# Norm, two kinds of attention, output mix and product-key experts

A Trainium2 kernel in raw Bass, and a series of changes to it. Each change is traced through the code, then its result is given.

Five engine programs run side by side in one block and are ordered only by semaphores. The first phase takes eight 128-row tiles of x and 16 meta rows through two halves of `xt`: act sums squares, dve scales, pe transposes and projects, and pool and act keep the results. A loop over four head pairs then passes each unit through pe scores, dve `magnitude` and `softplus`, act `logs` and `weights`, and pe sums, with `az` in two halves, four score banks and four `sp` slots. The last loop runs over eight token tiles: pool gathers 128 expert rows per token through a ring of `NB` = 8 slots, and dve, act and pe consume them in 64 groups of two. The window-attention and routing steps of the next tile are placed in numbered slots of that loop.

## The inputs

The reference program's inputs, by name, type and shape:

~~~text
x: float32 [1, 1024, 1024]
meta_tokens: float32 [16, 1024]
ln_mix: float32 [1, 1024]
w_in: float32 [1, 1024, 2304]
sb_out_norm: float32 [1, 512]
swa_out_norm: float32 [1, 512]
sinks: float32 [1, 8]
w_out: float32 [1, 1024, 1024]
ln_ffn: float32 [1, 1024]
peer_query: float32 [1, 1024, 1024]
peer_sub_keys: float32 [1, 8, 2, 128, 64]
expert_u: float32 [1, 16384, 1024]
expert_v: float32 [1, 16384, 1024]
final_norm: float32 [1024]
~~~

## The kernel

This version passes the check below. Parts that the changes do not touch are left out, as marked.

~~~python
from contextlib import ExitStack
import numpy as np
import concourse.bass as bass
from concourse import mybir
F32 = mybir.dt.float32
U32 = mybir.dt.uint32
ALU = mybir.AluOpType
ACT = mybir.ActivationFunctionType
AX = mybir.AxisListType
P = 128
D = 1024
SEQ = 1024
META = 16
HD = 64
HEADS = 8
PAIRS = HEADS // 2
DC = D // P
NT = SEQ // P
L = SEQ + META
QKW = 3 * P
VW = HEADS * HD + P
CHUNK = 64
WIN = META + 3 * CHUNK
PREV = META + CHUNK
KCOLS = META + CHUNK + SEQ
EPS = 1e-6
QSCALE = HD ** -0.5
NKEYS = 128
NEXP = NKEYS * NKEYS
TOPK = 16
PH = 8
K = PH * TOPK
NEG = -1e30
NB = 8
GRP = 2
NG = K // GRP
SEGS = []
# ... lines 38 to 42 left out
NC = _at
UNITS = []
# ... lines 45 to 50 left out
NU = len(UNITS)
NADD = sum(u[0] < NT for u in UNITS)
SPANS = ((0, 512), (512, 512), (SEQ, META))
KEY_BANKS = (2, 3, 6, 7)
AHEAD = 2
ZB = 4
assert NU % ZB == 0 and NU % 2 == 0
SPB = 4
C_ID, C_TRI, C_ONES, C_M01, C_MNEG, C_PERM = (P * i for i in range(6))
C_IOTA = 6 * P
C_WM = C_IOTA + NC
C_GAIN = C_WM + 2 * WIN
C_LNM = C_GAIN + 8
C_ALL = C_LNM + DC
class Own:
    def __init__(self, engine, semaphore):
        self.engine, self.semaphore, self.n = engine, semaphore, 0
    def link(self, instruction):
        self.n += 1
        instruction.then_inc(self.semaphore, 1)
        self.engine.wait_ge(self.semaphore, self.n)
    def settle(self):
        if self.n:
            self.engine.wait_ge(self.semaphore, self.n)
            self.engine.sem_clear(self.semaphore)
            self.n = 0
def block_program(nc, x, meta, w_pair, w_v, w_kb, consts, rope_cs, w_out, sinks, ln_ffn, fnorm,
                  w_query, keys_t, experts, out):
    with ExitStack() as ctx:
        def sb(name, words):
            return ctx.enter_context(nc.sbuf_tensor(name, [P, words], F32))
        def sem(name):
            return ctx.enter_context(nc.semaphore(name))
        def scratch(name, shape):
            return nc.dram_tensor(name, shape, F32, kind="Internal").ap()
        def parts(region, sizes):
            at, views = 0, []
            for words in sizes:
                views.append(region[:, at:at + words])
                at += words
            return views
        def grid(view, a):
            return view.rearrange("p (a n) -> p a n", a=a)
        ps = ctx.enter_context(nc.psum_tensor("ps", [P, 8, 512], F32))
# ... lines 95 to 156 left out
        mx, nmx, se, rs, rden = (small[:, 4 + 8 * i:12 + 8 * i] for i in range(5))
        r2 = small[:, 44:46]
        r3 = small[:, 46:48]
        r4 = small[:, 48:50]
        gsum = small[:, 50:58]
        onecol = small[:, 58:59]
        epscol = small[:, 59:60]
        newton = small[:, 60:64]
        qb_dram = scratch("qb_dram", [P, PAIRS, SEQ])
        kb_dram = scratch("kb_dram", [P, KCOLS])
        vb_dram = scratch("vb_dram", [CHUNK + SEQ, P])
        oa_dram = scratch("oa_dram", [P, PAIRS, SEQ])
        consts_in, wv_in, wkb_in = sem("consts_in"), sem("wv_in"), sem("wkb_in")
        x_in = [sem("x_in0"), sem("x_in1")]
        squared, scaled, turned, xT_ready = sem("squared"), sem("scaled"), sem("turned"), sem("xT_ready")
        xT_kept, v_summed, v_kept = sem("xT_kept"), sem("v_summed"), sem("v_kept")
        zeroed, k_summed, k_kept, k_turned, k_roped = (
            sem("zeroed"), sem("k_summed"), sem("k_kept"), sem("k_turned"), sem("k_roped"))
        side_out = sem("side_out")
        wpair_in, proj_summed, proj_kept, q_turned, q_roped = (
            sem("wpair_in"), sem("proj_summed"), sem("proj_kept"), sem("q_turned"), sem("q_roped"))
        vpair_ready, qb_out, qb_free, oa_out, oT_free, oT_ready = (
            sem("vpair_ready"), sem("qb_out"), sem("qb_free"), sem("oa_out"), sem("oT_free"),
            sem("oT_ready"))
        z_ready, abs_ready, log_ready, sp_ready, tri_done, acc_ready, w_ready, w_used = (
            sem("z_ready"), sem("abs_ready"), sem("log_ready"), sem("sp_ready"), sem("tri_done"),
            sem("acc_ready"), sem("w_ready"), sem("w_used"))
        eps_set = sem("eps_set")
        wout_in, wq_in = sem("wout_in"), sem("wq_in")
        wout_scaled = sem("wout_scaled")
        tile_in, score_done, max_ready, exp_ready, p_ready = (
            sem("tile_in"), sem("score_done"), sem("max_ready"), sem("exp_ready"), sem("p_ready"))
        pt_done, pt_kept_a, pt_kept_v, ob_done, ob_ready, ssq_done, r2_ready = (
            sem("pt_done"), sem("pt_kept_a"), sem("pt_kept_v"), sem("ob_done"), sem("ob_ready"),
            sem("ssq_done"), sem("r2_ready"))
        mix_done, h2_ready, h2_squared, hn_ready = (
            sem("mix_done"), sem("h2_ready"), sem("h2_squared"), sem("hn_ready"))
        hnT_done, hnT_kept, qT_done, qT_kept, key_done, key_kept = (
            sem("hnT_done"), sem("hnT_kept"), sem("qT_done"), sem("qT_kept"), sem("key_done"),
            sem("key_kept"))
        gate_in, gate_exp, routed = sem("gate_in"), sem("gate_exp"), sem("routed")
        rows_in = [sem(f"rows_in{i}") for i in range(NB)]
        idx_ready, dotted, gelu_ready, diag_ready, rows_used = (
            sem("idx_ready"), sem("dotted"), sem("gelu_ready"), sem("diag_ready"), sem("rows_used"))
        h2_copied, h2_free, h3_ready, h3_squared, out_ready, out_done = (
            sem("h2_copied"), sem("h2_free"), sem("h3_ready"), sem("h3_squared"), sem("out_ready"),
            sem("out_done"))
        passed = {}
        for name in ("pe", "act", "dve", "pool", "sp"):
            passed[name] = sem("passed_" + name)
        act_own, dve_own = sem("act_own"), sem("dve_own")
        def gate(eng, name, semaphore, value):
            eng.wait_ge(semaphore, value)
            eng.sem_inc(passed[name], 1)
        N_CONST = 5
        block = ctx.enter_context(nc.Block())
        @block.sync
        def _(sp_eng):
            e = sp_eng
            e.dma_start(cst[:, :], consts).then_inc(consts_in, 16)
            e.dma_start(xt[:, 0, :], x[0:P, :]).then_inc(x_in[0], 16)
            e.dma_start(xt[:, 1, :], x[P:2 * P, :]).then_inc(x_in[1], 16)
            e.dma_start(wv[:, :, :], w_v).then_inc(wv_in, 16)
            e.dma_start(wkb[:, :, :], w_kb).then_inc(wkb_in, 16)
            e.dma_start(r_wq[:, DC * VW:DC * VW + 2 * L], rope_cs).then_inc(wkb_in, 16)
            e.dma_start(sinkb[:, :], sinks.partition_broadcast(P)).then_inc(consts_in, 16)
            e.dma_start(lnb[:, :], ln_ffn.partition_broadcast(P)).then_inc(consts_in, 16)
            e.dma_start(fnb[:, :], fnorm.partition_broadcast(P)).then_inc(consts_in, 16)
            e.dma_start(keysT[:, :, :], keys_t).then_inc(consts_in, 16)
            e.dma_start(wpair[:, :, :], w_pair[0]).then_inc(wpair_in, 16)
            with nc.sync.Fori(1, NT // 2) as m:
                for u in range(2):
                    e.wait_ge(turned, 2 * m + u - 1)
                    e.dma_start(xt[:, u, :], x[bass.ds((2 * m + u) * P, P), :]).then_inc(x_in[u], 16)
            e.wait_ge(turned, NT - 1)
            e.dma_start(xt[0:META, 0, :], meta).then_inc(x_in[0], 16)
            e.wait_ge(zeroed, 1)
            e.dma_start(vb_dram[0:CHUNK, :], oT[0:CHUNK, 0:P]).then_inc(side_out, 16)
            e.dma_start(kb_dram[:, META:META + CHUNK], oT[:, 0:CHUNK]).then_inc(side_out, 16)
            e.wait_ge(v_kept, NT + 1 + AHEAD)
            e.dma_start(vb_dram[CHUNK:CHUNK + SEQ, :].rearrange("(n p) c -> p n c", p=P),
                        vall[:, 0:NT, HEADS * HD:VW]).then_inc(side_out, 16)
            e.dma_start(vprev[0:META, :], vall[0:META, NT, HEADS * HD:VW]).then_inc(side_out, 16)
            e.wait_ge(k_roped, 3)
            e.dma_start(kb_dram[:, META + CHUNK:KCOLS], ropx[:, 0:SEQ]).then_inc(side_out, 16)
            e.dma_start(kbcur[:, 0:META], ropx[:, SEQ:L]).then_inc(side_out, 16)
            e.wait_ge(side_out, 16 * 6)
            e.sem_inc(qb_free, 1)
            e.sem_inc(oT_free, 1)
            def pair_moves(hp, more):
                if more:
# ... lines 248 to 253 left out
                e.wait_ge(qb_out, 16 * hp + 16)
                e.sem_inc(qb_free, 1)
                e.wait_ge(oT_ready, hp + 1 + 1)
                e.dma_start(oa_dram[:, bass.ds(hp, 1), :], oT.rearrange("p (a n) -> p a n", a=1)
# ... lines 258 to 263 left out
            def load_tile(t):
                cols = bass.ds(t * P, P)
                e.dma_start(qb[:, :, :], qb_dram[:, :, cols]).then_inc(tile_in, 16)
                e.dma_start(kbcur[:, META:WIN], kb_dram[:, bass.ds(t * P + META, 3 * CHUNK)]).then_inc(tile_in, 16)
                e.dma_start(vprev[META:PREV, :], vb_dram[bass.ds(t * P, CHUNK), :]).then_inc(tile_in, 16)
                e.dma_start(vown[:, :], vb_dram[bass.ds(t * P + CHUNK, P), :]).then_inc(tile_in, 16)
                e.dma_start(oa[:, :, :], oa_dram[:, :, cols]).then_inc(tile_in, 16)
                e.dma_start(hs[:, :], x[cols, :]).then_inc(tile_in, 16)
# ... lines 272 to 276 left out
            def block_moves(b, more):
                if more:
                    e.wait_ge(h2_copied, b + 1)
                    load_tile(b + 1)
                e.wait_ge(out_ready, b + 1)
                e.dma_start(out[bass.ds(b * P, P), :], h2cur[:, :]).then_inc(out_done, 16)
                e.wait_ge(out_done, 16 * b + 16)
                e.sem_inc(h2_free, 1)
# ... lines 285 to 289 left out
        def _(pool):
            g = nc.gpsimd
            pool.sem_inc(xT_kept, AHEAD)
            g.memset(oT[:, 0:P], 0.0).then_inc(zeroed, 1)
            def keep_xT(n, u, rows):
                gate(pool, "pool", xT_ready, n + 1 + AHEAD)
                g.tensor_copy(xnT[:, :, bass.ds(n * P, rows)], xTc[:, u, :, 0:rows]).then_inc(xT_kept, 1)
            with g.Fori(0, NT // 2) as m:
                for u in range(2):
                    keep_xT(2 * m + u, u, P)
            keep_xT(NT, 0, META)
            with g.Fori(0, PAIRS) as hp:
                gate(pool, "pool", proj_summed, 7 * hp + 1)
                pool.wait_ge(v_kept, NT + 1 + AHEAD)
                g.tensor_copy(vpair[:, 0:NT, :], vall[:, 0:NT, bass.ds(hp * P, P)])
                g.tensor_copy(vpair[0:META, NT, :], vall[0:META, NT, bass.ds(hp * P, P)]
                              ).then_inc(vpair_ready, 1)
                for u, (j, t0, w, h) in enumerate(UNITS[:NADD]):
                    gate(pool, "pool", tri_done, NU * hp + u + 1)
                    own = P if t0 == P * j else 0
                    if own:
                        i = g.tensor_copy(acc[:, h, t0:t0 + P], sp[:, u % SPB, 0:P])
                    if w > own:
                        i = g.tensor_tensor(acc[:, h, t0 + own:t0 + w], acc[:, h, t0 + own:t0 + w],
                                            sp[:, u % SPB, own:w], ALU.add)
                    i.then_inc(acc_ready, 1)
            with g.Fori(0, NT) as b:
                for k in range(K):
                    if k % (K // 2) == 0:
                        gate(pool, "pool", idx_ready, 2 * b + k // (K // 2) + 1)
                    gate(pool, "pool", rows_used, K * b + k + 1)
                    g.indirect_dma_start(uv[:, k % NB, :], None, experts,
                                         bass.IndirectOffsetOnAxis(idxcur_u[:, k:k + 1], 0)
                                         ).then_inc(rows_in[k % NB], 16)
        @block.scalar
        def _(act):
            a = nc.scalar
            own = Own(act, act_own)
            link = own.link
            act.sem_inc(v_kept, AHEAD)
            act.sem_inc(w_ready, ZB)
            act.wait_ge(consts_in, 16 * N_CONST)
            def rsqrt_mean(r, sums, n):
                link(a.activation(r, sums, ACT.Ln, scale=1.0 / n, bias=epscol[0:r.shape[0], :]))
                return a.activation(r, r, ACT.Exp, scale=-0.5)
            act.wait_ge(eps_set, 1)
            def front(n, u, rows, m):
                act.wait_ge(x_in[u], 16 * m + 16)
                link(a.activation((hncur, h2cur)[u][0:rows, :], xt[0:rows, u, :], ACT.Square,
                                  accum_out=nssq[0:rows, u:u + 1]))
                rsqrt_mean(nr[0:rows, u:u + 1], nssq[0:rows, u:u + 1], D).then_inc(squared, 1)
            def back(n, u, rows):
                act.wait_ge(v_summed, n + 1 + AHEAD)
                a.activation(vall[0:rows, bass.ds(n, 1), 0:512], ps[0:rows, 4 + 2 * u:5 + 2 * u, :], ACT.Copy)
                a.activation(vall[0:rows, bass.ds(n, 1), 512:VW], ps[0:rows, 5 + 2 * u:6 + 2 * u, 0:P], ACT.Copy
                             ).then_inc(v_kept, 1)
            front(0, 0, P, 0)
            own.settle()
            with a.Fori(0, NT // 2 - 1) as m:
                front(2 * m + 1, 1, P, m)
                back(2 * m, 0, P)
                front(2 * m + 2, 0, P, m + 1)
                back(2 * m + 1, 1, P)
                own.settle()
            front(NT - 1, 1, P, NT // 2 - 1)
            back(NT - 2, 0, P)
            front(NT, 0, META, NT // 2)
            back(NT - 1, 1, P)
            back(NT, 0, META)
            for i, (c0, w) in enumerate(SPANS):
                act.wait_ge(k_summed, i + 1)
                a.activation(ropx[:, c0:c0 + w], ps[:, i, 0:w], ACT.Copy).then_inc(k_kept, 1)
            kept = ([(qpair, c0, w, QSCALE) for c0, w in SPANS[:2]] + [(kpair, c0, w, 1.0) for c0, w in SPANS]
                    + [(ropx, c0, w, QSCALE) for c0, w in SPANS[:2]])
            own.settle()
            with a.Fori(0, PAIRS) as hp:
                for i, (dst, c0, w, s) in enumerate(kept):
                    if i == 5:
                        gate(act, "act", qb_free, hp + 1)
                    act.wait_ge(proj_summed, 7 * hp + i + 1)
                    a.activation(dst[:, c0:c0 + w], ps[:, 4 + i % 2, 0:w], ACT.Copy, scale=s).then_inc(proj_kept, 1)
                def logs(u):
                    j, t0, w, h = UNITS[u]
                    r = P if j < NT else META
                    act.wait_ge(abs_ready, NU * hp + u + 1)
                    link(a.activation(az[0:r, u % 2, 0:w], az[0:r, u % 2, 0:w], ACT.Exp, scale=-1.0))
                    a.activation(az[0:r, u % 2, 0:w], az[0:r, u % 2, 0:w], ACT.Ln, bias=1.0).then_inc(log_ready, 1)
                def weights(u):
                    j, t0, w, h = UNITS[u]
                    r = P if j < NT else META
                    gate(act, "act", w_used, NU * hp + u + 1)
                    act.wait_ge(tri_done, NU * hp + u + 1)
                    a.activation(wb[0:r, u % 2, 0:w], ps[0:r, u % ZB, 0:w], ACT.Exp).then_inc(w_ready, 1)
                for u in range(NU + 2):
                    if u < NU:
                        logs(u)
                    if u >= 2:
                        weights(u - 2)
                own.settle()
            def tile_step(step, t):
                if step == "exp":
                    act.wait_ge(max_ready, t + 1)
                    for h in range(HEADS):
                        a.activation(ssb[:, h, :], ssb[:, h, :], ACT.Exp, bias=nmx[:, h:h + 1],
                                     accum_out=rs[:, h:h + 1])
                    a.activation(se, se, ACT.Exp).then_inc(exp_ready, 1)
                elif step == "pT":
                    for i in range(2):
                        act.wait_ge(pt_done, 4 * t + i + 1)
                        last = a.activation(pT[0:PREV, 0, 4 * i:4 * i + 4, :],
                                            grid(ps[0:PREV, 2 + i, :], 4), ACT.Copy)
                    last.then_inc(pt_kept_a, 1)
                elif step == "ob":
                    act.wait_ge(tile_in, 96 * t + 96)
                    a.activation(sq[:, 0:4, :], oa[:, :, :], ACT.Square)
                    act.wait_ge(ob_done, t + 1)
                    a.activation(sq[:, 4:8, :], grid(ps[:, 6, :], 4), ACT.Square)
                    a.activation(ob[:, :, :], grid(ps[:, 6, :], 4), ACT.Copy).then_inc(ob_ready, 1)
                elif step == "h2sq":
                    act.wait_ge(h2_ready, t + 1)
                    link(a.activation(hnn[:, :], hs[:, :], ACT.Square, accum_out=r3[:, 0:1]))
                    rsqrt_mean(r3[:, 1:2], r3[:, 0:1], D).then_inc(h2_squared, 1)
                elif step == "r2":
                    act.wait_ge(ssq_done, t + 1)
                    rsqrt_mean(r2, ps[:, 7, 0:2], HEADS * HD).then_inc(r2_ready, 1)
                elif step == "hnT":
                    for i in range(2):
                        act.wait_ge(hnT_done, 2 * t + i + 1)
                        a.activation(hnT[:, 4 * i:4 * i + 4, :], grid(ps[:, 2 + i, :], 4), ACT.Copy
                                     ).then_inc(hnT_kept, 1)
                elif step == "qT":
                    for i in range(2):
                        act.wait_ge(qT_done, PH * t + 4 * i + 4)
                        a.activation(qT[:, 4 * i:4 * i + 4, :], grid(ps[:, 4 + i, :], 4), ACT.Copy
                                     ).then_inc(qT_kept, 1)
                elif step == "keys":
                    for i, bank in enumerate(KEY_BANKS):
                        act.wait_ge(key_done, 4 * t + i + 1)
                        a.activation(s_all[:, 4 * i:4 * i + 4, :], grid(ps[:, bank, :], 4), ACT.Copy
                                     ).then_inc(key_kept, 1)
                elif step == "gexp":
                    act.wait_ge(gate_in, t + 1)
                    a.activation(gn, gn, ACT.Exp).then_inc(gate_exp, 1)
            at = {8: "exp", 11: "pT", 14: "ob", 16: "r2", 21: "h2sq", 24: "hnT", 33: "qT", 35: "keys", 55: "gexp"}
            for step in at.values():
                tile_step(step, 0)
                if step == "ob":
                    act.wait_ge(wout_in, 16)
                    for c in range(2 * PAIRS):
                        last = a.activation(wout[:, c, :], wout[:, c, :], ACT.Copy, scale=mixgain[:, c:c + 1])
                    last.then_inc(wout_scaled, 1)
            def experts_of(b, more):
                for n in range(NG):
                    act.wait_ge(dotted, K * b + GRP * (n + 1))
                    a.activation(gel[:, GRP * n:GRP * n + GRP], actv[:, GRP * n:GRP * n + GRP], ACT.Gelu
                                 ).then_inc(gelu_ready, 1)
                    if more and n in at:
                        tile_step(at[n], b + 1)
                act.wait_ge(h3_ready, b + 1 + 1)
                link(a.activation(hncur[:, :], h2cur[:, :], ACT.Square, accum_out=r4[:, 0:1]))
                rsqrt_mean(r4[:, 1:2], r4[:, 0:1], D).then_inc(h3_squared, 1)
# ... lines 451 to 455 left out
        @block.vector
        def _(dve):
            v = nc.vector
            own = Own(dve, dve_own)
            link = own.link
            dve.sem_inc(xT_ready, AHEAD)
            dve.sem_inc(q_roped, AHEAD)
            dve.sem_inc(oT_ready, 1)
            dve.sem_inc(routed, 1)
            dve.sem_inc(h3_ready, 1)
            v.memset(onecol, 1.0)
            v.memset(epscol, EPS).then_inc(eps_set, 1)
            dve.wait_ge(consts_in, 16 * N_CONST)
            def polish(r, sums, n):
                rows, w = r.shape
                m, q = (newton[0:rows, w * i:w * i + w] for i in range(2))
                v.tensor_scalar(m, sums, 1.0 / n, EPS, ALU.mult, ALU.add)
                link(v.tensor_tensor(q, r, r, ALU.mult))
                link(v.tensor_tensor(q, q, m, ALU.mult))
                link(v.tensor_scalar(q, q, -0.5, 1.5, ALU.mult, ALU.add))
                link(v.tensor_tensor(r, r, q, ALU.mult))
            def front(n, u, rows):
                dve.wait_ge(squared, n + 1)
                polish(nr[0:rows, u:u + 1], nssq[0:rows, u:u + 1], D)
                v.tensor_scalar(xt[0:rows, u, :], xt[0:rows, u, :], nr[0:rows, u:u + 1], None, ALU.mult
                                ).then_inc(scaled, 1)
            def back(n, u, rows):
                dve.wait_ge(xT_kept, n + 1)
                dve.wait_ge(v_summed, n + 1)
                dve.wait_ge(turned, n + 1)
                for c in range(0, DC, 4):
                    last = v.tensor_tensor(
                        xTc[:, u, c:c + 4, 0:rows], grid(ps[:, 2 * u + c // 4, :], 4)[:, :, 0:rows],
                        lnmix[:, c:c + 4].unsqueeze(2).to_broadcast([P, 4, rows]), ALU.mult)
                last.then_inc(xT_ready, 1)
            front(0, 0, P)
            own.settle()
            with v.Fori(0, NT // 2 - 1) as m:
                front(2 * m + 1, 1, P)
                back(2 * m, 0, P)
                front(2 * m + 2, 0, P)
                back(2 * m + 1, 1, P)
                own.settle()
            front(NT - 1, 1, P)
            back(NT - 2, 0, P)
            front(NT, 0, META)
            back(NT - 1, 1, P)
            back(NT, 0, META)
            def rotate(bank, c0, w):
                cols = slice(c0, c0 + w)
                v.tensor_tensor(ropt[:, cols], ps[:, bank, 0:w], sin[:, cols], ALU.mult)
                link(v.tensor_tensor(ropx[:, cols], ropx[:, cols], cos[:, cols], ALU.mult))
                return v.tensor_tensor(ropx[:, cols], ropx[:, cols], ropt[:, cols], ALU.add)
            for i, (c0, w) in enumerate(SPANS):
                dve.wait_ge(k_turned, i + 1)
                rotate(3 + i, c0, w).then_inc(k_roped, 1)
            own.settle()
            with v.Fori(0, PAIRS) as hp:
                for i, (c0, w) in enumerate(SPANS[:2]):
                    dve.wait_ge(q_turned, 2 * hp + i + 1)
                    rotate(4 + i, c0, w).then_inc(q_roped, 1)
                def magnitude(u):
                    j, t0, w, h = UNITS[u]
                    r = P if j < NT else META
                    if u >= 2:
                        dve.wait_ge(sp_ready, NU * hp + u - 1)
                    dve.wait_ge(z_ready, NU * hp + u + 1)
                    v.tensor_scalar(az[0:r, u % 2, 0:w].bitcast(U32), ps[0:r, u % ZB, 0:w].bitcast(U32),
                                    0x7FFFFFFF, None, ALU.bitwise_and).then_inc(abs_ready, 1)
                def softplus(u):
                    j, t0, w, h = UNITS[u]
                    r = P if j < NT else META
                    if u >= SPB:
                        dve.wait_ge(acc_ready, NADD * hp + min(u - SPB + 1, NADD))
                    dve.wait_ge(log_ready, NU * hp + u + 1)
                    i = v.scalar_tensor_tensor(out=sp[0:r, u % SPB, 0:w], in0=ps[0:r, u % ZB, 0:w], scalar=0.0,
                                               in1=az[0:r, u % 2, 0:w], op0=ALU.max, op1=ALU.add)
                    if t0 == P * j:
                        link(i)
                        i = v.tensor_tensor(sp[:, u % SPB, 0:P], sp[:, u % SPB, 0:P], mask01, ALU.mult)
                    i.then_inc(sp_ready, 1)
                for u in range(NU + 1):
                    if u < NU:
                        magnitude(u)
                    if u >= 1:
                        softplus(u - 1)
                dve.wait_ge(oT_free, hp + 1)
                dve.wait_ge(w_used, NU * hp + NU + AHEAD)
                v.tensor_copy(grid(oT, 2), ps[:, 6:8, :]).then_inc(oT_ready, 1)
                own.settle()
            def top16(values, places, scores, rest, rows):
                for row in rows:
                    last = v.max(values[:, row, 0:8], scores[:, row, :])
# ... lines 549 to 559 left out
            def tile_step(step, t):
# ... lines 561 to 597 left out
                elif step == "cands":
# ... lines 599 to 606 left out
                    link(last)
                elif step == "gate":
                    v.tensor_tensor(gn3, tops[:, :, :], tops[:, :, 0:1].to_broadcast([P, PH, TOPK]),
                                    ALU.subtract).then_inc(gate_in, 1)
# ... lines 611 to 618 left out
                elif step[0] == "top":
                    if step[1] == 0:
                        gate(dve, "dve", key_kept, 4 * t + 4)
                    top16(topv, topi, s_all, s_tmp, (2 * step[1], 2 * step[1] + 1))
                elif step[0] == "pick":
                    h = step[1]
                    top16(tops, pos, cs, cs2, (h,))
                    link(v.tensor_copy(posf[:, h, :], pos[:, h, :]))
                    link(v.tensor_tensor(eq[:, :, :], posf[:, h, :].unsqueeze(2).to_broadcast([P, TOPK, NC]),
                                         iota.unsqueeze(1).to_broadcast([P, TOPK, NC]), ALU.is_equal))
                    link(v.tensor_tensor(eq[:, :, :], eq[:, :, :],
                                         ci[:, h, :].unsqueeze(1).to_broadcast([P, TOPK, NC]), ALU.mult))
                    link(v.tensor_reduce(idxf3[:, h, :], eq[:, :, :], AX.X, ALU.add))
            at = {7: "mask", 9: "norm", 12: "pT", 17: "r2", 20: "h2", 22: "hn", 45: "cands", 54: "gate",
                  57: "routed"}
            at.update({37 + i: ("top", i) for i in range(PH)})
            at.update({46 + i: ("pick", i) for i in range(PH)})
            for n in sorted(at):
                tile_step(at[n], 0)
            def experts_of(b, more):
                v.tensor_copy(idxcur_u[:, K // 2:K], idxn_u[:, K // 2:K]).then_inc(idx_ready, 1)
                v.tensor_copy(hncur[:, :], hnn)
                dve.wait_ge(routed, b + 1 + 1)
                link(v.tensor_copy(gcur, gn))
                for n in range(NG + 1):
                    if n < NG:
# ... lines 645 to 651 left out
                    if n > 0:
# ... lines 653 to 655 left out
                        for k in range(GRP * m, GRP * m + GRP):
                            v.tensor_scalar(diag[:, k % 4, :], ident, gel[:, k:k + 1], gcur[:, k:k + 1],
                                            ALU.mult, ALU.mult).then_inc(diag_ready, 1)
                    if more and n in at:
                        tile_step(at[n], b + 1)
                dve.wait_ge(rows_used, K * b + K + NB)
                hg = h2cur[:, :].rearrange("p (a n) -> p a n", a=2)
                v.tensor_tensor(hg, ps[:, 0:2, :], hg, ALU.add).then_inc(h3_ready, 1)
                dve.wait_ge(h3_squared, b + 1)
                polish(r4[:, 1:2], r4[:, 0:1], D)
                v.scalar_tensor_tensor(out=h2cur[:, :], in0=h2cur[:, :], scalar=r4[:, 1:2], in1=fnb[:, :],
                                       op0=ALU.mult, op1=ALU.mult).then_inc(out_ready, 1)
            own.settle()
            with v.Fori(0, NT - 1) as b:
                experts_of(b, True)
                own.settle()
            experts_of(NT - 1, False)
        @block.tensor
        def _(pe):
            t_ = nc.tensor
            pe.sem_inc(v_summed, AHEAD)
            pe.sem_inc(w_used, AHEAD)
            pe.sem_inc(rows_used, NB)
            pe.wait_ge(consts_in, 16 * N_CONST)
            def front(n, u, rows):
                pe.wait_ge(xT_ready, n + 1)
                pe.wait_ge(scaled, n + 1)
                for c in range(DC):
                    last = t_.transpose(ps[:, 2 * u + c // 4, P * (c % 4):P * (c % 4) + rows],
                                        xt[0:rows, u, P * c:P * c + P], ident[0:rows, 0:rows])
                last.then_inc(turned, 1)
            def back(n, u, rows):
                pe.wait_ge(v_kept, n + 1)
                pe.wait_ge(xT_ready, n + 1 + AHEAD)
                for bank, c0, w in ((4 + 2 * u, 0, 512), (5 + 2 * u, 512, P)):
                    for c in range(DC):
                        last = t_.matmul(ps[0:rows, bank, 0:w], xTc[:, u, c, 0:rows], wv[:, c, c0:c0 + w],
                                         start=c == 0, stop=c == DC - 1)
                last.then_inc(v_summed, 1)
            front(0, 0, P)
            pe.wait_ge(wv_in, 16)
            with t_.Fori(0, NT // 2 - 1) as m:
                front(2 * m + 1, 1, P)
                back(2 * m, 0, P)
                front(2 * m + 2, 0, P)
                back(2 * m + 1, 1, P)
            front(NT - 1, 1, P)
            back(NT - 2, 0, P)
            front(NT, 0, META)
            back(NT - 1, 1, P)
            back(NT, 0, META)
            pe.wait_ge(wkb_in, 32)
            pe.wait_ge(xT_kept, NT + 1 + AHEAD)
            for i, (c0, w) in enumerate(SPANS):
# ... lines 710 to 720 left out
            with t_.Fori(0, PAIRS) as hp:
# ... lines 722 to 732 left out
                for i, (c0, w) in enumerate(SPANS[:2]):
                    t_.matmul(ps[:, 4 + i, 0:w], perm, ropx[:, c0:c0 + w], start=True, stop=True
                              ).then_inc(q_turned, 1)
                def scores(u):
                    j, t0, w, h = UNITS[u]
                    r = P if j < NT else META
                    rows = slice(HD * h, HD * h + HD)
                    gate(pe, "pe", w_ready, NU * hp + u + 1)
                    t_.matmul(ps[0:r, u % ZB, 0:w], kpair[rows, P * j:P * j + r], qpair[rows, t0:t0 + w],
                              start=True, stop=False, skip_group_check=True).then_inc(z_ready, 1)
# ... lines 743 to 760 left out
                def weigh(u):
                    j, t0, w, h = UNITS[u]
                    r = P if j < NT else META
                    first = not any(x[3] == h and x[1] // 512 == t0 // 512 for x in UNITS[:u])
                    gate(pe, "pe", w_ready, NU * hp + u + 1 + ZB)
                    t_.matmul(ps[HD * h:HD * h + HD, 6 + t0 // 512, t0 % 512:t0 % 512 + w],
                              vpair[0:r, j, HD * h:HD * h + HD], wb[0:r, u % 2, 0:w], start=first,
                              stop=j == NT, skip_group_check=True).then_inc(w_used, 1)
# ... lines 769 to 779 left out
            def tile_step(step, t):
# ... lines 781 to 813 left out
                elif step[0] == "mix":
# ... lines 815 to 820 left out
                    last.then_inc(mix_done, 1)
                elif step == "hnT":
                    pe.wait_ge(hn_ready, t + 1)
                    for c in range(DC):
# ... lines 825 to 828 left out
                elif step[0] == "query":
# ... lines 830 to 833 left out
                    for c in range(DC):
                        last = t_.matmul(ps[:, 4 + h // 4, P * (h % 4):P * (h % 4) + P], wq[:, c, P * h:P * h + P],
                                         hnT[:, c, :], start=c == 0, stop=c == DC - 1)
                    last.then_inc(qT_done, 1)
                elif step == "keys":
                    pe.wait_ge(qT_kept, 2 * t + 2)
                    for i, bank in enumerate(KEY_BANKS):
                        rows = slice(HD * (i // 2), HD * (i // 2) + HD)
                        for h in range(4):
                            last = t_.matmul(ps[:, bank, P * h:P * h + P], qT[rows, 4 * (i % 2) + h, :],
                                             keysT[rows, 4 * (i % 2) + h, :], start=True, stop=True)
                        last.then_inc(key_done, 1)
            at = {5: "scores", 10: "pT", 13: "pv", 14: "ssq", 23: "hnT", 34: "keys"}
            at.update({15 + i: ("mix", i) for i in range(4)})
            at.update({25 + i: ("query", i) for i in range(PH)})
            for n in sorted(at):
                tile_step(at[n], 0)
            def experts_of(b, more):
                for n in range(NG):
                    for k in range(GRP * n, GRP * n + GRP):
                        if k == 0:
                            pe.wait_ge(h3_ready, b + 1)
                        pe.wait_ge(diag_ready, K * b + k + 1)
                        for i in range(2):
                            last = t_.matmul(ps[:, i, :], diag[:, k % 4, :],
                                             uv[:, k % NB, D + 512 * i:D + 512 * i + 512], start=k == 0,
                                             stop=k == K - 1)
                        last.then_inc(rows_used, 1)
                    if more and n in at:
                        tile_step(at[n], b + 1)
            with t_.Fori(0, NT - 1) as b:
                experts_of(b, True)
# ... lines 866 to 883 left out
def rope_table():
    f = np.float32
    half = HD // 2
    freq = f(10000.0) ** (-np.arange(half, dtype=f) / f(half))
    position = np.concatenate([np.arange(META, L), np.arange(META)]).astype(f)
    angle = (position[None, :] * np.tile(freq, P // half)[:, None]).astype(f)
    sign = np.where(np.arange(P) % HD < half, f(-1), f(1))[:, None]
    return np.concatenate([np.cos(angle), sign * np.sin(angle)], axis=1).astype(f)
def kernel(x, meta_tokens, ln_mix, w_in, sb_out_norm, swa_out_norm, sinks, w_out, ln_ffn, peer_query,
# ... lines 893 to 895 left out
    def rows(w):
        return w.reshape(-1, P, w.shape[-1]).transpose(1, 0, 2)
# ... lines 898 to 920 left out
    for name, array in given:
        arrays["in_" + name] = np.ascontiguousarray(array)
        args.append(nc.dram_tensor("in_" + name, array.shape, F32, kind="ExternalInput").ap())
    out = nc.dram_tensor("result", (SEQ, D), F32, kind="ExternalOutput").ap()
# ... lines 925 to 928 left out
~~~

## The check

Each version is built for the chip and then run in the instruction-level simulator with its race detector on. The run must end, and the outputs must be finite and agree with the reference within bounds. A version can fail by a data race (a PSUM bank conflict among them), a semaphore race, a deadlock, NaN or inf, wrong values, a read of memory that it has not written, or a refusal by the build. The simulator fills memory that was never written with NaN and refuses most reads of bytes that still belong to an earlier tile.

## Change 1, to the kernel above

~~~diff
--- before.py
+++ after.py
@@ -166,7 +166,7 @@
         kb_dram = scratch("kb_dram", [P, KCOLS])
         vb_dram = scratch("vb_dram", [CHUNK + SEQ, P])
         oa_dram = scratch("oa_dram", [P, PAIRS, SEQ])
-        consts_in, wv_in, wkb_in = sem("consts_in"), sem("wv_in"), sem("wkb_in")
+        consts_in, side_in, wv_in, wkb_in = sem("consts_in"), sem("side_in"), sem("wv_in"), sem("wkb_in")
         x_in = [sem("x_in0"), sem("x_in1")]
         squared, scaled, turned, xT_ready = sem("squared"), sem("scaled"), sem("turned"), sem("xT_ready")
         xT_kept, v_summed, v_kept = sem("xT_kept"), sem("v_summed"), sem("v_kept")
@@ -208,7 +208,7 @@
         def gate(eng, name, semaphore, value):
             eng.wait_ge(semaphore, value)
             eng.sem_inc(passed[name], 1)
-        N_CONST = 5
+        N_SIDE = 4
         block = ctx.enter_context(nc.Block())
         @block.sync
         def _(sp_eng):
@@ -328,8 +328,12 @@
             link = own.link
             act.sem_inc(v_kept, AHEAD)
             act.sem_inc(w_ready, ZB)
-            act.wait_ge(consts_in, 16 * N_CONST)
+            act.wait_ge(consts_in, 16)
+            def log_exp_table():
+                act.sem_inc(passed["act"], 1)
+                a.preload_act_table_set("natural_log_exp_and_others")
             def rsqrt_mean(r, sums, n):
+                log_exp_table()
                 link(a.activation(r, sums, ACT.Ln, scale=1.0 / n, bias=epscol[0:r.shape[0], :]))
                 return a.activation(r, r, ACT.Exp, scale=-0.5)
             act.wait_ge(eps_set, 1)
@@ -344,16 +348,15 @@
                 a.activation(vall[0:rows, bass.ds(n, 1), 512:VW], ps[0:rows, 5 + 2 * u:6 + 2 * u, 0:P], ACT.Copy
                              ).then_inc(v_kept, 1)
             front(0, 0, P, 0)
+            front(1, 1, P, 0)
             own.settle()
             with a.Fori(0, NT // 2 - 1) as m:
-                front(2 * m + 1, 1, P, m)
-                back(2 * m, 0, P)
-                front(2 * m + 2, 0, P, m + 1)
-                back(2 * m + 1, 1, P)
+                for u in range(2):
+                    front(2 * m + 2 + u, u, P, m + 1)
+                    back(2 * m + u, u, P)
                 own.settle()
-            front(NT - 1, 1, P, NT // 2 - 1)
+            front(NT, 0, META, NT // 2)
             back(NT - 2, 0, P)
-            front(NT, 0, META, NT // 2)
             back(NT - 1, 1, P)
             back(NT, 0, META)
             for i, (c0, w) in enumerate(SPANS):
@@ -362,6 +365,7 @@
             kept = ([(qpair, c0, w, QSCALE) for c0, w in SPANS[:2]] + [(kpair, c0, w, 1.0) for c0, w in SPANS]
                     + [(ropx, c0, w, QSCALE) for c0, w in SPANS[:2]])
             own.settle()
+            log_exp_table()
             with a.Fori(0, PAIRS) as hp:
                 for i, (dst, c0, w, s) in enumerate(kept):
                     if i == 5:
@@ -465,7 +469,7 @@
             dve.sem_inc(h3_ready, 1)
             v.memset(onecol, 1.0)
             v.memset(epscol, EPS).then_inc(eps_set, 1)
-            dve.wait_ge(consts_in, 16 * N_CONST)
+            dve.wait_ge(consts_in, 16)
             def polish(r, sums, n):
                 rows, w = r.shape
                 m, q = (newton[0:rows, w * i:w * i + w] for i in range(2))
@@ -676,7 +680,7 @@
             pe.sem_inc(v_summed, AHEAD)
             pe.sem_inc(w_used, AHEAD)
             pe.sem_inc(rows_used, NB)
-            pe.wait_ge(consts_in, 16 * N_CONST)
+            pe.wait_ge(consts_in, 16)
             def front(n, u, rows):
                 pe.wait_ge(xT_ready, n + 1)
                 pe.wait_ge(scaled, n + 1)
~~~

The change lowers the consts_in waits of act, dve and pe to 16, declares side_in and N_SIDE, moves act's front calls earlier, and adds log_exp_table preloads; the five loads on consts_in stay. Two things are to be checked: whether consts_in can reach 16 only once the cst load has landed, and whether act's new front and back order leaves every wait on x_in and v_summed satisfiable.

Five loads on SP end in `.then_inc(consts_in, 16)`: `cst`, then `sinkb`, `lnb`, `fnb` and `keysT`. No SP wait stands between them, so all five can be in flight together, and the total is 80. Act now asks `act.wait_ge(consts_in, 16)`. The Trainium skill's DMA page says that a transfer posts its 16 as separate increments from up to 16 engines, and that another transfer in flight on the same semaphore can fill the count. Fifteen increments from `cst` and one from `sinkb` make 16 while one engine's share of `cst` is still missing. The waits of dve and pe have the same gap, so no engine asks for all of `cst`.

The new order on act can be met. `front(n + 2)` needs a load that SP issues at `turned` n + 1, which needs nothing of act later than `front(n)`. `back(n)` needs `v_summed` n + 3: two preset, plus pe's `back(n)`, which stands behind pe's `front(n + 1)` where there is one, and act has already run that front. The meta front asks for 80 on `x_in[0]`, which receives five loads. The fault is the wait on `consts_in`.

Verdict: it fails with a semaphore race.

Result: the version failed with a semaphore race.

~~~text
SemaphoreRace: Activation (I-1347) waits for semaphore $100 consts_in >= 16, which can be met by SP (I-52) (incremented it to 16) and also by SP (I-61) (incremented it to 80): on hardware the wait may pass after either.
~~~

## Change 2, to the kernel above

~~~diff
--- before.py
+++ after.py
@@ -166,7 +166,7 @@
         kb_dram = scratch("kb_dram", [P, KCOLS])
         vb_dram = scratch("vb_dram", [CHUNK + SEQ, P])
         oa_dram = scratch("oa_dram", [P, PAIRS, SEQ])
-        consts_in, wv_in, wkb_in = sem("consts_in"), sem("wv_in"), sem("wkb_in")
+        consts_in, side_in, wv_in, wkb_in = sem("consts_in"), sem("side_in"), sem("wv_in"), sem("wkb_in")
         x_in = [sem("x_in0"), sem("x_in1")]
         squared, scaled, turned, xT_ready = sem("squared"), sem("scaled"), sem("turned"), sem("xT_ready")
         xT_kept, v_summed, v_kept = sem("xT_kept"), sem("v_summed"), sem("v_kept")
@@ -208,7 +208,7 @@
         def gate(eng, name, semaphore, value):
             eng.wait_ge(semaphore, value)
             eng.sem_inc(passed[name], 1)
-        N_CONST = 5
+        N_SIDE = 4
         block = ctx.enter_context(nc.Block())
         @block.sync
         def _(sp_eng):
@@ -230,6 +230,10 @@
                     e.dma_start(xt[:, u, :], x[bass.ds((2 * m + u) * P, P), :]).then_inc(x_in[u], 16)
             e.wait_ge(turned, NT - 1)
             e.dma_start(xt[0:META, 0, :], meta).then_inc(x_in[0], 16)
+            e.dma_start(sinkb[:, :], sinks.partition_broadcast(P)).then_inc(side_in, 16)
+            e.dma_start(lnb[:, :], ln_ffn.partition_broadcast(P)).then_inc(side_in, 16)
+            e.dma_start(fnb[:, :], fnorm.partition_broadcast(P)).then_inc(side_in, 16)
+            e.dma_start(keysT[:, :, :], keys_t).then_inc(side_in, 16)
             e.wait_ge(zeroed, 1)
             e.dma_start(vb_dram[0:CHUNK, :], oT[0:CHUNK, 0:P]).then_inc(side_out, 16)
             e.dma_start(kb_dram[:, META:META + CHUNK], oT[:, 0:CHUNK]).then_inc(side_out, 16)
@@ -328,8 +332,12 @@
             link = own.link
             act.sem_inc(v_kept, AHEAD)
             act.sem_inc(w_ready, ZB)
-            act.wait_ge(consts_in, 16 * N_CONST)
+            act.wait_ge(consts_in, 16)
+            def log_exp_table():
+                act.sem_inc(passed["act"], 1)
+                a.preload_act_table_set("natural_log_exp_and_others")
             def rsqrt_mean(r, sums, n):
+                log_exp_table()
                 link(a.activation(r, sums, ACT.Ln, scale=1.0 / n, bias=epscol[0:r.shape[0], :]))
                 return a.activation(r, r, ACT.Exp, scale=-0.5)
             act.wait_ge(eps_set, 1)
@@ -344,16 +352,15 @@
                 a.activation(vall[0:rows, bass.ds(n, 1), 512:VW], ps[0:rows, 5 + 2 * u:6 + 2 * u, 0:P], ACT.Copy
                              ).then_inc(v_kept, 1)
             front(0, 0, P, 0)
+            front(1, 1, P, 0)
             own.settle()
             with a.Fori(0, NT // 2 - 1) as m:
-                front(2 * m + 1, 1, P, m)
-                back(2 * m, 0, P)
-                front(2 * m + 2, 0, P, m + 1)
-                back(2 * m + 1, 1, P)
+                for u in range(2):
+                    front(2 * m + 2 + u, u, P, m + 1)
+                    back(2 * m + u, u, P)
                 own.settle()
-            front(NT - 1, 1, P, NT // 2 - 1)
+            front(NT, 0, META, NT // 2)
             back(NT - 2, 0, P)
-            front(NT, 0, META, NT // 2)
             back(NT - 1, 1, P)
             back(NT, 0, META)
             for i, (c0, w) in enumerate(SPANS):
@@ -362,6 +369,7 @@
             kept = ([(qpair, c0, w, QSCALE) for c0, w in SPANS[:2]] + [(kpair, c0, w, 1.0) for c0, w in SPANS]
                     + [(ropx, c0, w, QSCALE) for c0, w in SPANS[:2]])
             own.settle()
+            log_exp_table()
             with a.Fori(0, PAIRS) as hp:
                 for i, (dst, c0, w, s) in enumerate(kept):
                     if i == 5:
@@ -465,7 +473,7 @@
             dve.sem_inc(h3_ready, 1)
             v.memset(onecol, 1.0)
             v.memset(epscol, EPS).then_inc(eps_set, 1)
-            dve.wait_ge(consts_in, 16 * N_CONST)
+            dve.wait_ge(consts_in, 16)
             def polish(r, sums, n):
                 rows, w = r.shape
                 m, q = (newton[0:rows, w * i:w * i + w] for i in range(2))
@@ -676,7 +684,7 @@
             pe.sem_inc(v_summed, AHEAD)
             pe.sem_inc(w_used, AHEAD)
             pe.sem_inc(rows_used, NB)
-            pe.wait_ge(consts_in, 16 * N_CONST)
+            pe.wait_ge(consts_in, 16)
             def front(n, u, rows):
                 pe.wait_ge(xT_ready, n + 1)
                 pe.wait_ge(scaled, n + 1)
~~~

The change lowers the consts_in waits to 16, adds a second load of sinkb, lnb, fnb and keysT on side_in beside the first, moves act's front calls earlier and adds log_exp_table preloads. Two things are to be checked: whether consts_in at 16 can come only from the cst load, and whether both writes of sinkb, lnb, fnb and keysT are ordered with each other and before their readers.

The first copies of the loads stay at the head of SP: `cst`, `sinkb`, `lnb`, `fnb` and `keysT` each post 16 on `consts_in`, 80 in all, with no wait between them. Act's first wait is `act.wait_ge(consts_in, 16)`. By the Trainium skill's DMA page each of up to 16 engines posts its own increment, and transfers sharing a semaphore fill one another's count. Fifteen from `cst` and one from `sinkb` reach 16, so act can pass with part of `cst` unwritten; dve and pe ask for no more.

The second copies follow `e.wait_ge(turned, NT - 1)`. That needs tile 6, whose 128-partition load uses all 16 engines; each engine's increment lands after its earlier writes, so the first copies have landed. The `kb_dram` stores are also 128 partitions wide and come later on SP. `e.wait_ge(side_out, 16 * 6)` therefore covers the second copies before `oT_free` and `qb_free` rise, and dve and act wait for those before their tile steps. The double write is ordered; the wait on `consts_in` is ambiguous.

Verdict: it fails with a semaphore race.

Result: the version failed with a semaphore race.

~~~text
SemaphoreRace: Activation (I-1351) waits for semaphore $100 consts_in >= 16, which can be met by SP (I-52) (incremented it to 16) and also by SP (I-61) (incremented it to 80): on hardware the wait may pass after either.
~~~

## Change 3, to the kernel above

~~~diff
--- before.py
+++ after.py
@@ -166,7 +166,7 @@
         kb_dram = scratch("kb_dram", [P, KCOLS])
         vb_dram = scratch("vb_dram", [CHUNK + SEQ, P])
         oa_dram = scratch("oa_dram", [P, PAIRS, SEQ])
-        consts_in, wv_in, wkb_in = sem("consts_in"), sem("wv_in"), sem("wkb_in")
+        consts_in, side_in, wv_in, wkb_in = sem("consts_in"), sem("side_in"), sem("wv_in"), sem("wkb_in")
         x_in = [sem("x_in0"), sem("x_in1")]
         squared, scaled, turned, xT_ready = sem("squared"), sem("scaled"), sem("turned"), sem("xT_ready")
         xT_kept, v_summed, v_kept = sem("xT_kept"), sem("v_summed"), sem("v_kept")
@@ -208,7 +208,7 @@
         def gate(eng, name, semaphore, value):
             eng.wait_ge(semaphore, value)
             eng.sem_inc(passed[name], 1)
-        N_CONST = 5
+        N_SIDE = 4
         block = ctx.enter_context(nc.Block())
         @block.sync
         def _(sp_eng):
@@ -219,10 +219,6 @@
             e.dma_start(wv[:, :, :], w_v).then_inc(wv_in, 16)
             e.dma_start(wkb[:, :, :], w_kb).then_inc(wkb_in, 16)
             e.dma_start(r_wq[:, DC * VW:DC * VW + 2 * L], rope_cs).then_inc(wkb_in, 16)
-            e.dma_start(sinkb[:, :], sinks.partition_broadcast(P)).then_inc(consts_in, 16)
-            e.dma_start(lnb[:, :], ln_ffn.partition_broadcast(P)).then_inc(consts_in, 16)
-            e.dma_start(fnb[:, :], fnorm.partition_broadcast(P)).then_inc(consts_in, 16)
-            e.dma_start(keysT[:, :, :], keys_t).then_inc(consts_in, 16)
             e.dma_start(wpair[:, :, :], w_pair[0]).then_inc(wpair_in, 16)
             with nc.sync.Fori(1, NT // 2) as m:
                 for u in range(2):
@@ -230,6 +226,10 @@
                     e.dma_start(xt[:, u, :], x[bass.ds((2 * m + u) * P, P), :]).then_inc(x_in[u], 16)
             e.wait_ge(turned, NT - 1)
             e.dma_start(xt[0:META, 0, :], meta).then_inc(x_in[0], 16)
+            e.dma_start(sinkb[:, :], sinks.partition_broadcast(P)).then_inc(side_in, 16)
+            e.dma_start(lnb[:, :], ln_ffn.partition_broadcast(P)).then_inc(side_in, 16)
+            e.dma_start(fnb[:, :], fnorm.partition_broadcast(P)).then_inc(side_in, 16)
+            e.dma_start(keysT[:, :, :], keys_t).then_inc(side_in, 16)
             e.wait_ge(zeroed, 1)
             e.dma_start(vb_dram[0:CHUNK, :], oT[0:CHUNK, 0:P]).then_inc(side_out, 16)
             e.dma_start(kb_dram[:, META:META + CHUNK], oT[:, 0:CHUNK]).then_inc(side_out, 16)
@@ -328,8 +328,12 @@
             link = own.link
             act.sem_inc(v_kept, AHEAD)
             act.sem_inc(w_ready, ZB)
-            act.wait_ge(consts_in, 16 * N_CONST)
+            act.wait_ge(consts_in, 16)
+            def log_exp_table():
+                act.sem_inc(passed["act"], 1)
+                a.preload_act_table_set("natural_log_exp_and_others")
             def rsqrt_mean(r, sums, n):
+                log_exp_table()
                 link(a.activation(r, sums, ACT.Ln, scale=1.0 / n, bias=epscol[0:r.shape[0], :]))
                 return a.activation(r, r, ACT.Exp, scale=-0.5)
             act.wait_ge(eps_set, 1)
@@ -344,16 +348,15 @@
                 a.activation(vall[0:rows, bass.ds(n, 1), 512:VW], ps[0:rows, 5 + 2 * u:6 + 2 * u, 0:P], ACT.Copy
                              ).then_inc(v_kept, 1)
             front(0, 0, P, 0)
+            front(1, 1, P, 0)
             own.settle()
             with a.Fori(0, NT // 2 - 1) as m:
-                front(2 * m + 1, 1, P, m)
-                back(2 * m, 0, P)
-                front(2 * m + 2, 0, P, m + 1)
-                back(2 * m + 1, 1, P)
+                for u in range(2):
+                    front(2 * m + 2 + u, u, P, m + 1)
+                    back(2 * m + u, u, P)
                 own.settle()
-            front(NT - 1, 1, P, NT // 2 - 1)
+            front(NT, 0, META, NT // 2)
             back(NT - 2, 0, P)
-            front(NT, 0, META, NT // 2)
             back(NT - 1, 1, P)
             back(NT, 0, META)
             for i, (c0, w) in enumerate(SPANS):
@@ -362,6 +365,7 @@
             kept = ([(qpair, c0, w, QSCALE) for c0, w in SPANS[:2]] + [(kpair, c0, w, 1.0) for c0, w in SPANS]
                     + [(ropx, c0, w, QSCALE) for c0, w in SPANS[:2]])
             own.settle()
+            log_exp_table()
             with a.Fori(0, PAIRS) as hp:
                 for i, (dst, c0, w, s) in enumerate(kept):
                     if i == 5:
@@ -465,7 +469,7 @@
             dve.sem_inc(h3_ready, 1)
             v.memset(onecol, 1.0)
             v.memset(epscol, EPS).then_inc(eps_set, 1)
-            dve.wait_ge(consts_in, 16 * N_CONST)
+            dve.wait_ge(consts_in, 16)
             def polish(r, sums, n):
                 rows, w = r.shape
                 m, q = (newton[0:rows, w * i:w * i + w] for i in range(2))
@@ -676,7 +680,7 @@
             pe.sem_inc(v_summed, AHEAD)
             pe.sem_inc(w_used, AHEAD)
             pe.sem_inc(rows_used, NB)
-            pe.wait_ge(consts_in, 16 * N_CONST)
+            pe.wait_ge(consts_in, 16)
             def front(n, u, rows):
                 pe.wait_ge(xT_ready, n + 1)
                 pe.wait_ge(scaled, n + 1)
~~~

The change moves the loads of sinkb, lnb, fnb and keysT behind the meta load onto side_in, lowers the consts_in waits to 16, moves act's front calls earlier and adds log_exp_table preloads. Two things are to be checked: whether every read of sinkb, lnb, fnb and keysT is ordered after its load, and whether act's front rewrites nssq and nr only after dve has read them.

The four loads now follow the meta load on SP, each posting on `side_in`. Behind them SP stores `kb_dram` twice from 128 partitions, so those stores use all 16 DMA engines. The Trainium skill's DMA page states that an engine's semaphore increment lands only after every earlier write from that engine. `e.wait_ge(side_out, 16 * 6)` asks for all six transfers, so the four loads have landed before SP raises `qb_free` and `oT_free`. Dve waits for `oT_free` inside its PAIRS loop, ahead of all its tile steps and of `fnb` in `experts_of`. Pe's `keys` reads `keysT` behind `qT_kept`, which act raises after its gate on `qb_free`. `consts_in` carries only `cst`, so 16 is its full count.

`nssq` and `nr` have two columns. Act's `front(n)` waits for the load of tile n, which SP issues at `turned` n - 1. Pe's `front(n - 2)` raises that after `scaled` n - 1, the last operation of dve's `front(n - 2)`, behind every `polish` read of that column. For the meta rows, n = 8, SP asks `turned` for 7. Each rewrite follows its readers.

Verdict: it passes the check.

Result: the version passed the check.

## Change 4, to the kernel above

~~~diff
--- before.py
+++ after.py
@@ -676,7 +676,7 @@
             pe.sem_inc(v_summed, AHEAD)
             pe.sem_inc(w_used, AHEAD)
             pe.sem_inc(rows_used, NB)
-            pe.wait_ge(consts_in, 16 * N_CONST)
+            pe.wait_ge(consts_in, 16)
             def front(n, u, rows):
                 pe.wait_ge(xT_ready, n + 1)
                 pe.wait_ge(scaled, n + 1)
~~~

The change lowers the tensor engine's opening wait on consts_in from 16 * N_CONST to 16, while five loads still increment that semaphore and act and dve keep their waits. Two things are to be checked: whether consts_in at 16 guarantees that the whole cst load has landed, and whether the keysT load is ordered before the tensor engine's keys step reads it.

`cst` is the first of five SP loads that post 16 each on `consts_in`; `sinkb`, `lnb`, `fnb` and `keysT` follow with no SP wait between, for 80 in all. Pe now asks `pe.wait_ge(consts_in, 16)`. The Trainium skill's DMA page says that up to 16 engines post single increments as they finish, so transfers in flight on one semaphore mix their counts. Fifteen from `cst` and one from `sinkb` already give 16. The value does not say that `cst` has landed, and the wait can be met by different loads.

`keysT` is read in pe's `keys` step behind `pe.wait_ge(qT_kept, 2 * t + 2)`. Act raises `qT_kept`, and act's opening wait still asks `16 * N_CONST` = 80, so that load is ordered. Pe's first transposes stand behind `pe.wait_ge(scaled, n + 1)`, which dve raises after its own wait for 80. On a chip no operand would be read early; what is broken is the simulator's rule against a wait that several increments can satisfy.

Verdict: it fails with a semaphore race.

Result: the version failed with a semaphore race.

~~~text
SemaphoreRace: PE (I-4824) waits for semaphore $100 consts_in >= 16, which can be met by SP (I-52) (incremented it to 16) and also by SP (I-61) (incremented it to 80): on hardware the wait may pass after either.
~~~

## Change 5, to the kernel above

~~~diff
--- before.py
+++ after.py
@@ -465,7 +465,7 @@
             dve.sem_inc(h3_ready, 1)
             v.memset(onecol, 1.0)
             v.memset(epscol, EPS).then_inc(eps_set, 1)
-            dve.wait_ge(consts_in, 16 * N_CONST)
+            dve.wait_ge(consts_in, 16)
             def polish(r, sums, n):
                 rows, w = r.shape
                 m, q = (newton[0:rows, w * i:w * i + w] for i in range(2))
~~~

The change lowers the vector engine's opening wait on consts_in from 16 * N_CONST to 16, while five loads still increment that semaphore and act and pe keep their waits. Two things are to be checked: whether the loads of sinkb, lnb and fnb are ordered before dve reads them, and whether consts_in at 16 guarantees that the whole cst load has landed.

`fnb` is read in dve's `experts_of`, and dve's tile steps come after its PAIRS loop. Ahead of all of them, dve's first `front` waits for `squared` at 1. Act raises `squared` in its own `front(0, 0, P, 0)`, behind `act.wait_ge(consts_in, 16 * N_CONST)`, which asks for 80. Five loads of 16 give 80 only when every one has landed, so `sinkb`, `lnb` and `fnb` are ordered before dve reads anything.

Dve's opening wait itself asks `dve.wait_ge(consts_in, 16)`. SP issues `cst` and the four other loads on that semaphore with no wait between them. By the Trainium skill's DMA page each transfer's 16 arrives as separate increments from up to 16 engines, and a later transfer's early increments fill an earlier one's count: fifteen from `cst` and one from `sinkb` make 16. The wait can pass with a share of `cst` missing. Because `squared` still holds dve's reads back, a chip would not be harmed; the simulator's rule against a wait that different loads can meet is broken.

Verdict: it fails with a semaphore race.

Result: the version failed with a semaphore race.

~~~text
SemaphoreRace: DVE (I-2334) waits for semaphore $100 consts_in >= 16, which can be met by SP (I-52) (incremented it to 16) and also by SP (I-61) (incremented it to 80): on hardware the wait may pass after either.
~~~
